# A change to a kernel

A Trainium2 kernel in raw Bass. Each change is traced through the code before it is run; then its result is given, and at the end why.

## The inputs

From the reference program:

~~~python
D_MODEL = 1024
BATCH = 1
SEQ = 1024
DEPTH = 1
DEC_BATCH = 8
DEC_SEQ = 8
PAST_LEN = 1024
PAGE_SIZE = 128
M_HEADS = 4
M_DQK = 128
M_DV = D_MODEL // M_HEADS
M_CHUNK = 64
A_HEADS = 16
A_KV = 4
A_HD = D_MODEL // A_HEADS
A_GROUP = A_HEADS // A_KV
WINDOW = 128
WIN_CACHE = min(WINDOW, PAST_LEN)
D_FF = 4 * D_MODEL
EPS = 1e-6
F_BIAS = 3.0
_SIZES = (M_HEADS * M_DQK, M_HEADS * M_DQK, M_HEADS * M_DV, M_HEADS * M_DV, M_HEADS, M_HEADS,
          A_HEADS * A_HD, A_KV * A_HD, A_KV * A_HD, D_MODEL, D_MODEL)
D_IN = 2 * M_HEADS * M_DQK + 2 * M_HEADS * M_DV + 2 * M_HEADS + A_HEADS * A_HD + 2 * A_KV * A_HD + 2 * D_MODEL
kernel_name = 'hybrid_mlstm_swa_sink_decoder_step'
_drawn_inputs = setup_inputs
def setup_inputs(seed: int = 0) -> dict:
    key = jax.random.key(seed)
    ks = jax.random.split(key, 20)
    nrm = lambda k, shape, scale: jax.random.normal(k, shape, jnp.float32) * scale
    b_i = nrm(ks[9], (DEPTH, M_HEADS), 0.1)
    b_f = F_BIAS + nrm(ks[10], (DEPTH, M_HEADS), 0.5)
    return {
        'x_prompt': nrm(ks[0], (BATCH, SEQ, D_MODEL), 1.0),
        'x_sample': nrm(ks[1], (DEC_BATCH, DEC_SEQ, D_MODEL), 1.0),
        'state_C': nrm(ks[2], (DEPTH, DEC_BATCH, M_HEADS, M_DQK, M_DV), 0.3),
        'state_n': nrm(ks[3], (DEPTH, DEC_BATCH, M_HEADS, M_DQK), 1.0),
        'state_m': jax.random.uniform(ks[4], (DEPTH, DEC_BATCH, M_HEADS), jnp.float32, -1.0, 1.0),
        'cache_k': nrm(ks[5], (DEPTH, DEC_BATCH, WIN_CACHE, A_KV, A_HD), 1.0),
        'cache_v': nrm(ks[6], (DEPTH, DEC_BATCH, WIN_CACHE, A_KV, A_HD), 1.0),
        'norm_attn': 1.0 + nrm(ks[7], (DEPTH, D_MODEL), 0.02),
        'w_in': nrm(ks[8], (DEPTH, D_MODEL, D_IN), D_MODEL ** -0.5),
        'b_gate': jnp.concatenate([b_i, b_f], axis=-1),
        'mlstm_norm': 1.0 + nrm(ks[11], (DEPTH, M_HEADS * M_DV), 0.02),
        'sinks': nrm(ks[12], (DEPTH, A_HEADS), 0.5),
        'w_out': nrm(ks[13], (DEPTH, D_MODEL, D_MODEL), D_MODEL ** -0.5),
        'norm_mlp': 1.0 + nrm(ks[14], (DEPTH, D_MODEL), 0.02),
        'w_up': nrm(ks[15], (DEPTH, D_MODEL, D_FF), D_MODEL ** -0.5),
        'w_down': nrm(ks[16], (DEPTH, D_FF, D_MODEL), D_FF ** -0.5),
        'norm_final': 1.0 + nrm(ks[17], (D_MODEL,), 0.02),
    }
def setup_inputs(seed=0):
    import zlib
    import numpy as np
    out = dict(_drawn_inputs(seed))
    spreads = {}
    factors = {'mlstm_norm': 21.572, 'sinks': 200.0, 'norm_mlp': 9.047, 'norm_final': 23.528}
    for name, (base, spread) in spreads.items():
        noise = np.random.default_rng([zlib.crc32(name.encode()), seed]).standard_normal(out[name].shape)
        drawn = base * np.exp(spread * noise) if base else spread * noise
        out[name] = __import__('jax').numpy.asarray(drawn.astype(out[name].dtype))
    for name, factor in factors.items():
        out[name] = (out[name] * factor).astype(out[name].dtype)
    return out
~~~

## The kernel

This version passes the check below. Parts that the changes do not touch are left out, as marked.

~~~python
from contextlib import ExitStack
import concourse.bass as bass
from concourse import mybir
F32 = mybir.dt.float32
F32R = mybir.dt.float32r
ALU = mybir.AluOpType
ACT = mybir.ActivationFunctionType
P = 128
D = 1024
SEQ = 1024
NSEQ = 8
DSEQ = 8
T = SEQ + NSEQ * DSEQ
NT = (T + P - 1) // P
KT = D // P
MH = 4
DK = 128
DV = 256
VA = DV + 1
HD = 64
NKV = 4
GRP = 4
# ... lines 23 to 25 left out
BIG = 1e30
C_MQ, C_MK, C_MV, C_MO = 0, 512, 1024, 2048
C_GATE = 3072
C_AQ = 3080
C_AK = 4104
C_AV = 4360
C_GA = 4616
C_GB = 5640
WCOLS = 256
BLK = KT * (WCOLS + 8)
CHUNKS = [(0, 384), (384, 384), (768, 320)]
QK_SCALE = float(DK) ** -0.5
ATT_SCALE = float(HD) ** -0.5
NG = FF // WCOLS
# ... lines 40 to 49 stand in the diff
BLOCKS = block_list()
NPROJ = len(BLOCKS) - 4
NATURAL = ("v", "av", "out")
def n_units(b):
    return NT if BLOCKS[b][0] in NATURAL else 2 * len(CHUNKS)
# ... lines 55 to 57 left out
B_MLP = len(BLOCKS)
RING = 3
UP_UNITS = 2 * len(CHUNKS)
DN_UNITS = 2 * NT
def units_of(first, last):
    return [(b, u) for b in range(first, last + 1) for u in range(n_units(b))]
def spread(units, slots):
    n, out, at = sum(slots), [], 0
    for k in range(len(slots)):
        upto = -(-len(units) * sum(slots[:k + 1]) // n)
        out.append(units[at:upto])
# ... lines 69 to 75 stand in the diff
        for _u in range(n_units(_b)):
            GATES[_b, _u] = len(GATES)
def layer_kernel(nc, x_prompt, x_sample, state_C, state_n, state_m, cache_k, cache_v, norm_attn, w_in, b_gate,
                 mlstm_norm, sinks, w_out, norm_mlp, w_up, w_down, norm_final,
                 y_prompt, y_sample, p_C, p_n, p_m, p_k, p_v, s_C, s_n, s_m, s_k, s_v):
# ... lines 81 to 89 left out
    gate_rows = nc.dram_tensor("gate_rows", (2, MH, T), F32, kind="Internal").ap()
    ends_dram = nc.dram_tensor("ends_dram", (MH, 16), F32, kind="Internal").ap()
    mask_dram = nc.dram_tensor("mask_dram", (DSEQ, NSEQ * 192), F32, kind="Internal").ap()
    ctx = ExitStack()
    with ctx:
# ... lines 95 to 101 left out
        bank = [ctx.enter_context(nc.psum_tensor(f"bank{n}", [P, 512], F32)) for n in range(8)]
        ident = sb("ident", [P, P])
# ... lines 104 to 119 left out
        sig = sb("sig", [P, 2, 384])
# ... lines 121 to 126 left out
        with s:
# ... lines 128 to 141 left out
            with ExitStack() as s2:
                a2 = scope_alloc(s2)
# ... lines 144 to 147 left out
                kwz = a2("kwz", [64, NSEQ, P])
                hjunk = a2("hjunk", [P, DV])
                wgt = a2("wgt", [P, 2, 2, P])
                qs = a2("qs", [P, 2, 2, P])
                kw = a2("kw", [P, 2, 2, P])
            a2 = a
            row_i = a2("row_i", [MH, T])
            row_f = a2("row_f", [MH, T])
            row_t = a2("row_t", [MH, T])
            row_b = a2("row_b", [MH, T])
            row_m = a2("row_m", [MH, T])
            row_x = a2("row_x", [MH, T])
            row_r = a2("row_r", [MH, T])
            q4 = a2("q4", [P, T])
        vaug = (vaug0, vaug1)
# ... lines 163 to 176 stand in the diff
                smask = a2("smask", [P, NSEQ, 192])
                kc = a2("kc", [P, 2, NKV * HD])
                vc = a2("vc", [P, 2, NKV * HD])
                kcT = a2("kcT", [P, 2, 2, P])
                sprob = a2("sprob", [P, 2, 192])
                spT = a2("spT", [P, 2, P])
                o2 = a2("o2", [P, P])
                qsmp = a2("qsmp", [P, 2, NSEQ, GRP, DSEQ])
                sst = a2("sst", [P, 2, 6])
                kout = a2("kout", [P, 2, NKV * HD])
        with ExitStack() as s:
            a = scope_alloc(s)
            x2 = a("x2", [P, NT, D])
            hid_hi = a("hid_hi", [P, 2, 2, T], F32R)
            hid_lo = a("hid_lo", [P, 2, 2, T], F32R)
# ... lines 192 to 201 left out
        consts = sem("consts")
# ... lines 203 to 209 left out
        free_a = sem("free_a")
# ... lines 211 to 214 left out
        pool_chain = sem("pool_chain")
# ... lines 216 to 244 left out
        ml_t = sem("ml_t")
# ... lines 246 to 251 left out
        cin_out = sem("cin_out")
        pc_out = sem("pc_out")
# ... lines 254 to 258 left out
        at_p0 = sem("at_p0")
        at_p1 = sem("at_p1")
        at_v = sem("at_v")
        at_o = sem("at_o")
# ... lines 263 to 298 left out
        def mq(p, hh, at):
            return hT[:, p * GRP + hh, at]
        def mk(p, hh, at):
            return hT[:, p * GRP + 2 + hh, at]
        def half_view(n, rows):
            return bank[n][:, :].rearrange("p (k t) -> p k t", t=P)[:, :, 0:rows]
        RAW_DMAS = [{"aq": 4, "mo": 4, "ga": 4, "gb": 4, "out": 4}.get(x[0], 1) for x in BLOCKS]
# ... lines 306 to 308 left out
        def by_group(v):
            return v.rearrange("t (g c) -> t g c", g=GRP)
        def cols(i):
            return slice(i * P, i * P + rows_of(i))
        def done_before(b):
            if b < NPROJ:
                return gemm_a, FIRST_UNIT[b + 1]
# ... lines 316 to 322 stand in the diff
        def _(sp):
            def load_block(b):
                kind = BLOCKS[b][0]
                if b >= 2:
# ... lines 327 to 333 left out
                elif kind in ("v", "mk", "mq", "av", "ak"):
                    c0 = {"v": C_MV, "mk": C_MK, "mq": C_MQ, "av": C_AV, "ak": C_AK}[kind]
                    c0 += WCOLS * (BLOCKS[b][1] if len(BLOCKS[b]) > 1 else 0)
                    sp.dma_start(r, w_in_k[:, :, c0:c0 + WCOLS]).then_inc(raw_in[b % 2], 16)
                elif kind == "out":
                    cq = BLOCKS[b][1]
                    src = w_out[0].rearrange("(p h g c) n -> h p c g n", p=2, h=2, g=GRP)
                    for h in range(2):
                        for p in range(2):
                            sp.dma_start(r[64 * h:64 * h + 64, GRP * p:GRP * p + GRP, :],
                                         src[h, p, :, :, cq * WCOLS:(cq + 1) * WCOLS]).then_inc(raw_in[b % 2], 16)
                else:
                    c0 = {"aq": C_AQ, "mo": C_MO, "ga": C_GA, "gb": C_GB}[kind]
                    _, p, gg = BLOCKS[b]
                    for h in range(2):
                        for g in range(2):
                            at = c0 + (2 * p + h) * 256 + (2 * gg + g) * HD
                            sp.dma_start(r[:, :, (2 * g + h) * HD:(2 * g + h + 1) * HD],
                                         w_in_k[:, :, at:at + HD]).then_inc(raw_in[b % 2], 16)
            def small(dst, src):
                sp.dma_start(dst, src, allow_slow_non_contiguous=True).then_inc(const_in, 16)
# ... lines 355 to 403 left out
            def load_cin(n):
                p, hh, half = n // 4, n // 2 % 2, n % 2
                h = 2 * p + hh
                if n >= 2:
                    sp.wait_ge(cin_out, 32 * 4 * p if n % 4 < 2 else 32 * (n - 1))
                sp.dma_start(Cin[:, half, :, 0:DV],
                             state_C[0, 4 * half:4 * half + 4, h].rearrange("b k v -> k b v")).then_inc(cin_in[half], 16)
                sp.dma_start(Cin[:, half, :, DV:VA],
                             state_n[0, 4 * half:4 * half + 4, h].rearrange("b k -> k b").unsqueeze(2),
                             allow_slow_non_contiguous=True).then_inc(cin_in[half], 16)
            def store_cin(n):
                p, hh, half = n // 4, n // 2 % 2, n % 2
                h = 2 * p + hh
                sp.wait_ge(ml_sc, 4 * (n + 1))
                sp.dma_start(s_C[0, 4 * half:4 * half + 4, h].rearrange("b k v -> k b v"),
                             Cin[:, half, :, 0:DV]).then_inc(cin_out, 16)
                sp.dma_start(s_n[0, 4 * half:4 * half + 4, h].rearrange("b k -> k b").unsqueeze(2),
                             Cin[:, half, :, DV:VA], allow_slow_non_contiguous=True).then_inc(cin_out, 16)
# ... lines 422 to 425 left out
            def mlstm(p):
# ... lines 427 to 439 left out
                sp.dma_start(p_C[0, 0, 2 * p:2 * p + 2].rearrange("h k v -> k h v"),
                             Cst[:, :, 0:DV]).then_inc(pc_out, 16)
                sp.dma_start(p_n[0, 0, 2 * p:2 * p + 2].rearrange("h k -> k h").unsqueeze(2),
                             Cst[:, :, DV:VA], allow_slow_non_contiguous=True).then_inc(pc_out, 16)
# ... lines 444 to 446 left out
                fill(FILL_ML[p][2 * NT - 2])
                for n in range(4 * p + 2, 4 * p + 4):
                    store_cin(n)
                fill(FILL_ML[p][2 * NT - 1])
# ... lines 451 to 458 stand in the diff
                for n in range(16):
                    sp.dma_start(smask[n * DSEQ:(n + 1) * DSEQ, :, :].rearrange("t b c -> t (b c)"),
                                 mask_dram).then_inc(mask_io, 16)
                fill(FILL_ATT[32])
                for s in range(NSEQ):
# ... lines 464 to 468 left out
                    if s >= 1:
                        fill(FILL_ATT[33 + 2 * (s - 1)])
                        fill(FILL_ATT[34 + 2 * (s - 1)])
                fill(FILL_ATT[47])
                fill(FILL_ATT[48])
                sp.wait_ge(ko_e, 2)
                sp.dma_start(p_k[0, 0].rearrange("t h d -> t (h d)"), kout[:, 0, :]).then_inc(out_dma, 16)
                sp.dma_start(p_v[0, 0].rearrange("t h d -> t (h d)"), avn[:, NT - 2, :]).then_inc(out_dma, 16)
                for s in range(NSEQ):
                    at = slice(s * DSEQ, (s + 1) * DSEQ)
                    sp.dma_start(s_k[0, s, WIN - DSEQ:].rearrange("t h d -> t (h d)"),
                                 kout[at, 1, :]).then_inc(out_dma, 16)
                    sp.dma_start(s_v[0, s, WIN - DSEQ:].rearrange("t h d -> t (h d)"),
                                 avn[at, NT - 1, :]).then_inc(out_dma, 16)
# ... lines 483 to 521 left out
            sp.wait_ge(pc_out, 64)
            sp.wait_ge(cin_out, 32 * 8)
# ... lines 524 to 527 left out
        def _(pe):
            def tr(out, in_, rows):
                return nc.tensor.transpose(out, in_, ident[0:rows, 0:rows])
# ... lines 531 to 543 left out
            def proj_unit(b, u):
                n = FIRST_UNIT[b] + u
                if n >= RING:
                    pe.wait_ge(free_a, n - RING + 1)
# ... lines 548 to 562 left out
            def gate_transposes():
                pe.wait_ge(free_a, NT)
# ... lines 565 to 621 left out
            def ml_sampled(p, hh):
# ... lines 623 to 631 left out
                for half in range(2):
                    pe.wait_ge(cin_in[half], 32 * (2 * p + hh + 1))
# ... lines 634 to 649 left out
            def ml_transposes(s):
# ... lines 651 to 658 left out
                last.then_inc(ml_t, 1)
            def mlstm(p):
                pe.wait_ge(free_a, FIRST_UNIT[4 * p + 4])
# ... lines 662 to 679 left out
                    fill(FILL_ML[p][2 * i + 1])
                ml_transposes(s0 + NT - 1)
            def at_scores(u):
                i, kv = divmod(u, NKV)
                p, half = divmod(kv, 2)
# ... lines 685 to 695 stand in the diff
                pe.wait_ge(at_p, u + 1)
                if u > NKV:
                    pe.wait_ge(at_p0, u - NKV)
                if u >= 1:
                    pe.wait_ge(at_p1, u)
                for kb in range(2 if i else 1):
                    kb = kb if i else 1
# ... lines 703 to 722 stand in the diff
                if b >= 1:
                    pe.wait_ge(sk_e, b)
                for p in range(2):
                    last = tr(bank[3][:, p * P:(p + 1) * P], kc[:, b % 2, p * P:(p + 1) * P], P)
                last.then_inc(sk_t, 1)
            def ss_scores(b):
                pe.wait_ge(sk_e, b + 1)
                pe.wait_ge(ss_q, 1)
                if b >= 1:
                    pe.wait_ge(ss_m, b)
                for kv in range(NKV):
                    p, half = divmod(kv, 2)
                    at = slice(64 * half, 64 * half + 64)
# ... lines 736 to 742 stand in the diff
                if b >= 1:
                    pe.wait_ge(ss_te, b)
                tr(bank[5][:, 0:P], sprob[:, b % 2, 0:P], P)
                tr(bank[5][0:64, P:2 * P], sprob[:, b % 2, P:192], P).then_inc(ss_t, 1)
            def ss_values(b):
# ... lines 748 to 751 left out
                nc.tensor.matmul(bank[6][:, 0:256], spT[0:64, 1, :], avn[0:64, NT - 1, :], start=False,
                                 stop=True).then_inc(ss_v, 1)
            def ss_outputs(b):
                pe.wait_ge(ss_o2, b + 1)
                if b >= 1:
                    pe.wait_ge(ss_o, b)
                tr(bank[7][:, 0:P], o2[:, :], P).then_inc(ss_ot, 1)
            def attention():
# ... lines 760 to 765 stand in the diff
                    if u + 1 < n:
# ... lines 767 to 779 stand in the diff
                for b in range(NSEQ):
                    if b + 1 < NSEQ:
                        ss_keys(b + 1)
                    if b >= 1:
                        ss_outputs(b - 1)
                    ss_transposes(b)
                    fill(FILL_ATT[n + 1 + 2 * b])
# ... lines 787 to 789 left out
                    fill(FILL_ATT[n + 2 + 2 * b])
# ... lines 791 to 796 left out
            pe.wait_ge(consts, 1)
# ... lines 798 to 834 left out
            def up(g, wait_b, slot, hslot):
                pe.wait_ge(w_lo_done, wait_b)
                for u in range(UP_UNITS):
                    tile, (c0, cn) = u // 3, CHUNKS[u % 3]
                    n = hslot * UP_UNITS + u
                    pe.wait_ge(free_a, g * UP_UNITS + (PROJ_UNITS + u - 3))
# ... lines 841 to 848 left out
            def down(g, wait_b, slot, hslot):
                pe.wait_ge(w_lo_done, wait_b)
                pe.wait_ge(lo_done, g * UP_UNITS + UP_UNITS)
                for i in range(NT):
                    for half in range(2):
                        d = hslot * DN_UNITS + 2 * i + half
                        pe.wait_ge(free_v, g * DN_UNITS + (OUT_UNITS + 2 * i + half - 3))
# ... lines 856 to 875 left out
        def _(act):
            chain = [0]
            def link(ins):
                chain[0] += 1
                ins.then_inc(act_chain, 1)
                act.wait_ge(act_chain, chain[0])
            def split(b):
                act.wait_ge(raw_in[b % 2], RAW_AT[b])
                n = block_cols(b)
                nc.scalar.activation(w_hi[:, b % 2, 0:n], raw[:, b % 2, 0:n], ACT.Copy).then_inc(w_hi_done, 1)
            def square(t, src, to):
# ... lines 887 to 889 left out
                ins = nc.scalar.activation(to[0:rows, :], src, ACT.Square,
                                           accum_out=stat[0:rows, t // NT, t % NT:t % NT + 1])
                ins.then_inc(norm_sq, 1)
            def round_x(t):
                i = t % NT
                for h in range(2):
# ... lines 896 to 899 left out
                    nc.scalar.activation(xT_hi[:, 4 * h:4 * h + 4, cols(i)], half_view(4 + n % 4, rows_of(i)),
                                         ACT.Copy).then_inc(norm_hi, 1)
            def read_unit(b, u):
                kind = BLOCKS[b][0]
                n = FIRST_UNIT[b] + u
                src = bank[n % RING]
                act.wait_ge(gemm_a, n + 1)
                if kind == "v":
                    r = rows_of(u)
                    off = 8 if b == 0 else 0
                    if b == 0:
                        nc.scalar.activation(gnat[0:r, u, :], src[0:r, 0:8], ACT.Copy)
# ... lines 912 to 914 left out
                    dst = vaug[BLOCKS[b][1] // 2][0:r, u, BLOCKS[b][1] % 2, 0:DV]
                    nc.scalar.activation(dst, src[0:r, off:off + DV], ACT.Copy).then_inc(free_a, 1)
                elif kind == "av":
                    r = rows_of(u)
# ... lines 919 to 936 stand in the diff
                    c0, cn = CHUNKS[u % 3]
# ... lines 938 to 944 stand in the diff
                    act.wait_ge(gate_tp, wait)
                    return nc.scalar.activation(dst[:, at:at + n], bank[b][0:MH, c:c + n], ACT.Identity,
                                                bias=bias[:, :])
                row(row_i, 0, 512, 4, 0, bias_i, 1).then_inc(gate_ev, 1)
# ... lines 949 to 954 left out
                link(nc.scalar.activation(row_t[:, :], row_f[:, :], ACT.Abs))
                link(nc.scalar.activation(row_t[:, :], row_t[:, :], ACT.Exp, scale=-1.0))
                nc.scalar.activation(row_t[:, :], row_t[:, :], ACT.Ln, bias=1.0).then_inc(gate_ln, 1)
            def gate_exps():
                act.wait_ge(gate_arg, 1)
                nc.scalar.activation(row_t[:, :], row_t[:, :], ACT.Exp).then_inc(gate_exp, 1)
                nc.scalar.activation(q4[64:64 + MH, :], row_m[:, :], ACT.Exp, scale=-1.0).then_inc(gate_exp, 1)
                nc.scalar.activation(q4[96:96 + MH, :], row_i[:, :], ACT.Exp).then_inc(gate_exp, 1)
            def ml_first(s):
# ... lines 964 to 972 left out
                for hh in range(2):
                    ins = nc.scalar.activation(kw[0:n, s % 2, hh, :], bank[4][0:n, hh * P:(hh + 1) * P], ACT.Copy,
                                               scale=nat[0:n, i, 3, 2 * p + hh:2 * p + hh + 1])
                ins.then_inc(ml_kw, 1)
                act.wait_ge(ml_wa, s + 1)
                nc.scalar.activation(wgt[0:n, s % 2, :, 0:n], wgt[0:n, s % 2, :, 0:n], ACT.Exp).then_inc(ml_we, 1)
            def ml_second(s):
# ... lines 980 to 982 left out
                for hh in range(2):
                    ins = nc.scalar.activation(small[0:n, s % 2, hh:hh + 1], bank[6 + hh][0:n, DV:VA], ACT.Abs)
                ins.then_inc(ml_ab, 1)
                act.wait_ge(ml_rc, s + 1)
                if s >= 2:
                    act.wait_ge(ml_t, s - 1)
                nc.scalar.activation(hh_b[0:n, s % 2, :, 0, :], by_group(bank[6][0:n, 0:DV]), ACT.Copy,
                                     scale=small[0:n, s % 2, 2:3]).then_inc(ml_h0, 1)
                for hh in range(2):
# ... lines 992 to 994 left out
                    ins = nc.scalar.activation(by_group(hjunk[0:n, :]), hh_b[0:n, s % 2, :, hh, :], ACT.Square,
                                               accum_out=small[0:n, s % 2, 4 + hh:5 + hh])
                    ins.then_inc(ml_ss, 1)
            def ml_third(s):
                p, i = divmod(s, S_PER)
                n = rows_of(i)
                act.wait_ge(ml_t, s + 1)
# ... lines 1002 to 1025 left out
            def at_exps(u):
                i = u // NKV
                lo = 0 if i else P
                act.wait_ge(at_m, u + 1)
                nc.scalar.activation(ast[:, u % 2, 3, :], ast[:, u % 2, 3, :], ACT.Exp)
                for g in range(GRP):
                    v = prob[:, u % 2, g, lo:]
                    ins = nc.scalar.activation(v, v, ACT.Exp, bias=ast[:, u % 2, 2, g:g + 1], scale=ATT_SCALE,
                                               accum_out=ast[:, u % 2, 4, g:g + 1])
                ins.then_inc(at_e, 1)
            def at_prev(u):
# ... lines 1037 to 1052 stand in the diff
                    act.wait_ge(ss_s, b - 1)
                nc.scalar.activation(kcT[:, b % 2, :, :], bank[3][:, 0:256].rearrange("c (p w) -> c p w", p=2),
                                     ACT.Copy).then_inc(sk_e, 1)
            def ss_exps(b):
                act.wait_ge(ss_m, b + 1)
                nc.scalar.activation(sst[:, b % 2, 3:4], sst[:, b % 2, 3:4], ACT.Exp)
                nc.scalar.activation(sprob[:, b % 2, :], sprob[:, b % 2, :], ACT.Exp, bias=sst[:, b % 2, 2:3],
                                     scale=ATT_SCALE, accum_out=sst[:, b % 2, 4:5]).then_inc(ss_e, 1)
            def ss_pT(b):
# ... lines 1062 to 1064 left out
                nc.scalar.activation(spT[:, 0, :], bank[5][:, 0:P], ACT.Copy)
                nc.scalar.activation(spT[0:64, 1, :], bank[5][0:64, P:2 * P], ACT.Copy).then_inc(ss_te, 1)
            def ss_out(b):
                act.wait_ge(ss_ot, b + 1)
                for half in range(2):
                    at = slice(64 * half, 64 * half + 64)
                    src = bank[7][at, 0:P].rearrange("c (p h r) -> c p h r", p=2, h=2)[:, :, half, :]
                    dst = aqT[at, :, SEQ + b * DSEQ:SEQ + (b + 1) * DSEQ]
                    for p in range(2):
                        ins = nc.scalar.activation(dst[:, p * GRP:(p + 1) * GRP, :],
                                                   src[:, p, :].rearrange("c (g t) -> c g t", g=GRP), ACT.Copy)
                ins.then_inc(ss_o, 1)
            def attention_act():
                n = 8 * NKV
                at_exps(0)
                for u in range(n):
                    at_prev(u)
# ... lines 1082 to 1088 stand in the diff
                fill(FILL_ATT[n])
                ss_keys(0)
                ss_exps(0)
                for b in range(NSEQ):
                    if b + 1 < NSEQ:
# ... lines 1094 to 1097 left out
                    fill(FILL_ATT[n + 1 + 2 * b])
                    if b + 1 < NSEQ:
                        ss_exps(b + 1)
                    fill(FILL_ATT[n + 2 + 2 * b])
# ... lines 1102 to 1130 left out
            for i in range(NT):
                nc.scalar.activation(xT_hi[:, :, cols(i)], hT[:, :, cols(i)], ACT.Copy).then_inc(mg_hi, 1)
# ... lines 1133 to 1135 left out
            def split_mlp(raw_n, slot):
                act.wait_ge(raw_in[slot], raw_n)
                n = KT * WCOLS
                nc.scalar.activation(w_hi[:, slot, 0:n], raw[:, slot, 0:n], ACT.Copy).then_inc(w_hi_done, 1)
# ... lines 1140 to 1148 left out
            def read_up(g, hslot, raw_n, slot):
                for u in range(UP_UNITS):
# ... lines 1151 to 1157 left out
                    nc.scalar.activation(relu[:, u % 2, 0:cn], bank[n % 4][:, 0:cn], ACT.Relu).then_inc(free_a, 1)
                    act.wait_ge(free_a, g * UP_UNITS + (PROJ_UNITS + u + 1))
# ... lines 1160 to 1176 left out
        def _(dve):
            chain = [0]
            def link(ins):
                chain[0] += 1
                ins.then_inc(dve_chain, 1)
                dve.wait_ge(dve_chain, chain[0])
# ... lines 1183 to 1187 left out
            def normalise(t, src, dst, wait_slot):
# ... lines 1189 to 1194 left out
            def norm_tile(t, src, dst):
# ... lines 1196 to 1198 left out
                normalise(t, src, dst, slot).then_inc(norm_xn, 1)
# ... lines 1200 to 1208 left out
            def gate_scans():
                dve.wait_ge(gate_ln, 1)
                dve.wait_ge(consts, 3)
# ... lines 1212 to 1214 left out
                for b in range(NSEQ):
                    at = slice(SEQ + b * DSEQ, SEQ + (b + 1) * DSEQ)
                    ins = nc.vector.tensor_tensor_scan(row_m[:, at], row_f[:, at], row_i[:, at], sm_rows[:, b:b + 1],
# ... lines 1218 to 1223 left out
                def spread(v, c, n):
                    return v.unsqueeze(2).broadcast_to([MH, c, n])
# ... lines 1226 to 1235 left out
            def gate_ends():
# ... lines 1237 to 1240 left out
                nc.vector.tensor_copy(m_out[:, NSEQ:NSEQ + 1], row_m[:, SEQ - 1:SEQ]).then_inc(gate_fin, 1)
            def gate_columns():
                dve.wait_ge(gate_q4, 3)
                for b, i0, k, r in ((4, 0, 4, P), (5, 4, 4, P), (6, 8, 1, 64)):
                    for q in range(4):
                        if q != 1:
                            src = bank[b][0:r, 0:k * P].rearrange("t (i q h) -> t i q h", q=4, h=32)[:, :, q, 0:MH]
                            ins = nc.vector.tensor_copy(nat[0:r, i0:i0 + k, q, :], src)
                ins.then_inc(gate_nat, 1)
            def ml_first(s):
# ... lines 1251 to 1255 left out
                if s == 0:
                    dve.wait_ge(gate_nat, 1)
                    dve.wait_ge(consts, 3)
                mask = causal if n == P else causal8
                for hh in range(2):
                    ins = nc.vector.scalar_tensor_tensor(wgt[0:n, s % 2, hh, 0:n], bc[0:n, s % 2, hh, 0:n],
                                                         nat[0:n, i, 0, 2 * p + hh:2 * p + hh + 1], mask[0:n, 0:n],
                                                         ALU.add, ALU.min)
                ins.then_inc(ml_wa, 1)
# ... lines 1265 to 1269 left out
            def ml_norm(s):
                n = rows_of(s % S_PER)
                dve.wait_ge(ml_rs, s + 1)
                for hh in range(2):
                    v = hh_b[0:n, s % 2, :, hh, :]
                    ins = nc.vector.tensor_scalar(v, v, small[0:n, s % 2, 6 + hh:7 + hh], None, ALU.mult)
                ins.then_inc(ml_hn, 1)
            def sampled_states(p, hh):
                for b in range(NSEQ):
                    dve.wait_ge(ml_su, (2 * p + hh) * NSEQ + b + 1)
                    v = Cin[:, b // 4, b % 4, :]
                    nc.vector.scalar_tensor_tensor(v, v, dec[:, 2 * p + hh, 8 + b:9 + b], bank[4 + b % 2][:, 0:VA],
                                                   ALU.mult, ALU.add).then_inc(ml_sc, 1)
            def ml_second(s):
# ... lines 1284 to 1288 left out
                ins = nc.vector.reciprocal(small[0:n, s % 2, 2:4], small[0:n, s % 2, 2:4])
                ins.then_inc(ml_rc, 1)
# ... lines 1291 to 1293 left out
                if i < NT - 1:
# ... lines 1295 to 1301 left out
                    for hh in range(2):
                        ins = nc.vector.scalar_tensor_tensor(Cst[:, hh, :], Cst[:, hh, :],
                                                             dec[:, 2 * p + hh, i:i + 1], bank[4 + hh][:, 0:VA],
                                                             ALU.mult, ALU.add)
                    ins.then_inc(ml_c, 1)
# ... lines 1307 to 1314 left out
            def mlstm_dve(p):
                s0 = p * S_PER
# ... lines 1317 to 1325 left out
                        fill(FILL_ML[p][2 * i])
                        ml_first(s + 1)
                    fill(FILL_ML[p][2 * i + 1])
            def at_mask(u):
                i, kv = divmod(u, NKV)
# ... lines 1331 to 1337 stand in the diff
                for g in range(GRP):
                    src = bank[3 + g // 2][:, (g % 2) * 256 + lo:(g % 2) * 256 + 256]
                    ins = nc.vector.tensor_tensor_reduce(out=prob[:, u % 2, g, lo:], in0=src, in1=amask[:, lo:],
                                                         scale=1.0, scalar=-BIG, op0=ALU.add, op1=ALU.max,
                                                         accum_out=st[:, 0, g:g + 1])
                link(ins)
                sk = sink_b[:, kv * GRP:(kv + 1) * GRP]
                link(nc.vector.scalar_tensor_tensor(st[:, 1, :], st[:, 0, :], ATT_SCALE, sk, ALU.mult, ALU.max))
                nc.vector.tensor_scalar(st[:, 2, :], st[:, 1, :], -1.0, None, ALU.mult)
                nc.vector.tensor_tensor(st[:, 3, :], sk, st[:, 1, :], ALU.subtract).then_inc(at_m, 1)
            def at_divide(u):
                lo = 0 if u >= NKV else P
                dve.wait_ge(at_e, u + 1)
                st = ast[:, u % 2]
                link(nc.vector.tensor_tensor(st[:, 5, :], st[:, 4, :], st[:, 3, :], ALU.add))
                link(nc.vector.reciprocal(st[:, 5, :], st[:, 5, :]))
                for g in range(GRP):
                    v = prob[:, u % 2, g, lo:]
                    ins = nc.vector.tensor_scalar(v, v, st[:, 5, g:g + 1], None, ALU.mult)
# ... lines 1357 to 1365 stand in the diff
                    dve.wait_ge(mask_io, 16 * 17)
                if b >= 2:
                    dve.wait_ge(ss_t, b - 1)
                st = sst[:, b % 2]
                link(nc.vector.tensor_tensor_reduce(out=sprob[:, b % 2, :], in0=bank[4][:, 0:192], in1=smask[:, b, :],
                                                    scale=1.0, scalar=-BIG, op0=ALU.add, op1=ALU.max,
                                                    accum_out=st[:, 0:1]))
                link(nc.vector.scalar_tensor_tensor(st[:, 1:2], st[:, 0:1], ATT_SCALE, sink_s[:, :], ALU.mult, ALU.max))
                nc.vector.tensor_scalar(st[:, 2:3], st[:, 1:2], -1.0, None, ALU.mult)
                nc.vector.tensor_tensor(st[:, 3:4], sink_s[:, :], st[:, 1:2], ALU.subtract).then_inc(ss_m, 1)
            def ss_divide(b):
                dve.wait_ge(ss_e, b + 1)
                st = sst[:, b % 2]
                link(nc.vector.tensor_tensor(st[:, 5:6], st[:, 4:5], st[:, 3:4], ALU.add))
                link(nc.vector.reciprocal(st[:, 5:6], st[:, 5:6]))
                v = sprob[:, b % 2, :]
                nc.vector.tensor_scalar(v, v, st[:, 5:6], None, ALU.mult).then_inc(ss_p, 1)
            def ss_gather(b):
# ... lines 1384 to 1386 left out
                if b == 0:
                    link(nc.vector.memset(o2[:, :], 0.0))
                for kv in range(NKV):
                    at = slice(32 * kv, 32 * kv + 32)
                    half = kv % 2
                    ins = nc.vector.tensor_copy(o2[at, 64 * half:64 * half + 64], bank[6][at, kv * HD:(kv + 1) * HD])
                ins.then_inc(ss_o2, 1)
# ... lines 1394 to 1406 stand in the diff
                                                .rearrange("c g (b t) -> c g b t", t=DSEQ))
                ins.then_inc(ss_q, 1)
                fill(FILL_ATT[n])
                ss_mask(0)
                ss_divide(0)
                for b in range(NSEQ):
                    fill(FILL_ATT[n + 1 + 2 * b])
# ... lines 1414 to 1417 left out
                    fill(FILL_ATT[n + 2 + 2 * b])
            def gated(b, u):
                kind, p, gg = BLOCKS[b]
                m = GATES[b, u]
                tile, (c0, cn) = u // 3, CHUNKS[u % 3]
                j = p * GRP + 2 * gg + tile
# ... lines 1424 to 1429 stand in the diff
                    dve.wait_ge(sg_use, m - 5)
                    nc.vector.tensor_tensor(h, h, g, ALU.mult).then_inc(sg_use, 1)
                else:
                    a = aqT[:, j, c0:c0 + cn]
                    dve.wait_ge(sg_use, 48)
                    link(nc.vector.tensor_tensor(a, a, g, ALU.mult))
                    nc.vector.tensor_tensor(h, h, a, ALU.add).then_inc(sg_use, 1)
# ... lines 1437 to 1468 left out
            for cq in range(4):
                for i in range(NT):
# ... lines 1471 to 1478 left out
                    nc.vector.tensor_tensor(v, bank[m % 4][0:r, 0:WCOLS], v, ALU.add).then_inc(free_v, 1)
# ... lines 1480 to 1492 left out
            def hidden(g, hslot, count, slot):
                for u in range(UP_UNITS):
                    tile, (c0, cn) = u // 3, CHUNKS[u % 3]
                    dve.wait_ge(free_a, g * UP_UNITS + (PROJ_UNITS + u + 1))
# ... lines 1497 to 1505 left out
            def accumulate(g, hslot, i):
                for half in range(2):
                    r = rows_of(i)
                    d = hslot * DN_UNITS + 2 * i + half
                    dve.wait_ge(gemm_v, g * DN_UNITS + (OUT_UNITS + 2 * i + half + 1))
                    v = x2[0:r, i, half * 512:half * 512 + 512]
                    nc.vector.tensor_tensor(v, bank[4 + d % 4][0:r, :], v, ALU.add).then_inc(free_v, 1)
# ... lines 1513 to 1537 left out
        def _(pool):
            chain = [0]
            def link(ins):
                chain[0] += 1
                ins.then_inc(pool_chain, 1)
                pool.wait_ge(pool_chain, chain[0])
            def keep_where(t, pattern, base, ch, op, fill):
                return nc.gpsimd.affine_select(out=t, in_=t, compare_op=op, fill=fill, base=base, pattern=pattern,
                                               channel_multiplier=ch)
            nc.gpsimd.memset(neghalf[:, :], -0.5)
            link(nc.gpsimd.memset(ident[:, :], 0.0))
            keep_where(ident[:, :], [[-1, P]], 0, 1, ALU.not_equal, 1.0).then_inc(consts, 1)
# ... lines 1550 to 1570 left out
            nc.gpsimd.memset(q4[:, :], 0.0).then_inc(consts, 1)
            link(nc.gpsimd.memset(row_r[:, :], 1.0))
            nc.gpsimd.memset(row_r[:, 0:SEQ:P], 0.0)
            nc.gpsimd.memset(row_r[:, SEQ:T:DSEQ], 0.0).then_inc(consts, 1)
            def ml_query(s):
# ... lines 1576 to 1578 left out
                if i == 0:
                    pool.wait_ge(free_a, FIRST_UNIT[4 * p + 4])
# ... lines 1581 to 1586 left out
                for hh in range(2):
                    dst = qz[:, hh, :].rearrange("c (b x) -> c b x", x=72)[:, :, 0:DSEQ]
                    ins = nc.gpsimd.tensor_tensor(dst, mq(p, hh, cols(i)).rearrange("c (b t) -> c b t", t=DSEQ),
                                                  bc[:, s % 2, 2 + hh, 0:n].rearrange("c (b t) -> c b t", t=DSEQ),
                                                  ALU.mult)
                ins.then_inc(ml_qs, 1)
# ... lines 1593 to 1611 left out
            for p in range(2):
                if p:
                    pool.wait_ge(pc_out, 32)
                    nc.gpsimd.memset(Cst[:, :, :], 0.0).then_inc(ml_cl, 1)
                s0 = p * S_PER
                ml_query(s0)
                for s in range(s0, s0 + S_PER):
                    if s + 1 < s0 + S_PER:
                        ml_query(s + 1)
                    if s == s0 + NT - 2:
                        ml_keys(s + 1, 0)
                    if s == s0 + NT - 1:
                        ml_keys(s, 1)
                    ml_rms(s)
            pool.wait_ge(cin_out, 32 * 8)
# ... lines 1627 to 1637 stand in the diff
            keep_where(old, [[0, NSEQ], [1, P]], -1, -1, ALU.is_ge, -BIG)
            link(keep_where(new, [[0, NSEQ], [0, NSEQ], [-1, DSEQ]], 0, 1, ALU.is_ge, -BIG))
            keep_where(new, [[1, NSEQ], [-1, NSEQ], [0, DSEQ]], 0, 0, ALU.is_equal, -BIG).then_inc(mask_made, 1)
            for t in range(NT, 3 * NT):
                rms(t)
_INS = ["x_prompt", "x_sample", "state_C", "state_n", "state_m", "cache_k", "cache_v", "norm_attn", "w_in", "b_gate",
        "mlstm_norm", "sinks", "w_out", "norm_mlp", "w_up", "w_down", "norm_final"]
_OUTS = [(1, SEQ, D), (NSEQ, DSEQ, D), (1, 1, MH, DK, DV), (1, 1, MH, DK), (1, 1, MH),
         (1, 1, WIN, NKV, HD), (1, 1, WIN, NKV, HD), (1, NSEQ, MH, DK, DV), (1, NSEQ, MH, DK), (1, NSEQ, MH),
         (1, NSEQ, WIN, NKV, HD), (1, NSEQ, WIN, NKV, HD)]
# ... lines 1648 to 1663 left out
~~~

## The check

Each version is built for the chip and then run in the instruction-level simulator with its race detector on. The run must end, and the outputs must be finite and agree with the reference within bounds. A version can fail by a data race, a semaphore race, a deadlock, NaN or inf, wrong values, a read of memory that it has not written, or a refusal by the build. The simulator fills memory that was never written with NaN and refuses most reads of bytes that still belong to an earlier tile.

## Change 1, to the kernel above

~~~diff
--- before.py
+++ after.py
@@ -40,10 +40,10 @@
 def rows_of(i):
     return P if i < NT - 1 else T - P * (NT - 1)
 def block_list():
-    out = [("v", 0), ("v", 1), ("mk", 0), ("mq", 0), ("v", 2), ("v", 3), ("mk", 1), ("mq", 1), ("av",), ("ak",)]
-    out += [(kind, 0, 0) for kind in ("mo", "ga")]
-    out += [("aq", p, gg) for p in range(2) for gg in range(2)]
-    out += [(kind, p, gg) for p, gg in ((0, 1), (1, 0), (1, 1)) for kind in ("mo", "ga")]
+    out = [("v", 0), ("v", 1), ("mk", 0), ("mq", 0), ("v", 2), ("v", 3), ("mk", 1), ("mq", 1)]
+    out += [("av",), ("mo", 0, 0), ("ga", 0, 0), ("mo", 0, 1)]
+    out += [("ak",)] + [("aq", p, gg) for p in range(2) for gg in range(2)]
+    out += [("ga", 0, 1)] + [(kind, 1, gg) for gg in range(2) for kind in ("mo", "ga")]
     out += [("gb", p, gg) for p in range(2) for gg in range(2)]
     out += [("out", cq) for cq in range(4)]
     return out
@@ -69,7 +69,7 @@
         at = upto
     return out
 FILL_ML = [spread(units_of(4, 7), [2, 1] * NT), spread(units_of(8, 11), [2, 1] * NT)]
-FILL_ATT = spread(units_of(16, 21), [3] * 32 + [20] + [3] * 16)
+FILL_ATT = spread(units_of(17, 21), [3] * 32 + [20] + [3] * 16)
 GATES = {}
 for _b in range(NPROJ):
     if BLOCKS[_b][0] in ("mo", "ga", "gb"):
@@ -163,14 +163,14 @@
         with ExitStack() as s:
             a = scope_alloc(s)
             a("under_hT", [P, KT, T])
-            akT = a("akT", [P, 2, T])
             avn = a("avn", [P, NT, NKV * HD])
+            akz = a("akz", [P, NKV, T])
             aqT = a("aqT", [P, KT, T])
             with ExitStack() as s2:
                 a2 = scope_alloc(s2)
                 amask = a2("amask", [P, 2 * P])
                 prob = a2("prob", [P, 2, GRP, 2 * P])
-                pT = a2("pT", [P, 2, GRP * P])
+                pT = a2("pT", [P, 2, 2, GRP * P])
                 ast = a2("ast", [P, 2, 6, GRP])
             with ExitStack() as s2:
                 a2 = scope_alloc(s2)
@@ -316,7 +316,7 @@
             return gemm_v, NT * (b - NPROJ + 1)
         S_PER = NT
         ML_BLOCKS = ((4, 7), (8, 11))
-        AQ_BLOCKS = (12, 15)
+        AQ_BLOCKS = (12, 16)
         GB_BLOCKS = (22, 25)
         block = ctx.enter_context(nc.Block())
         @block.sync
@@ -451,8 +451,8 @@
             def attention():
                 for u in range(8 * NKV):
                     fill(FILL_ATT[u])
-                sp.wait_ge(at_v, 8 * NKV)
-                sp.wait_ge(at_o, 8 * NKV)
+                sp.wait_ge(at_v, 4 * NKV)
+                sp.wait_ge(at_o, 4 * NKV)
                 sp.wait_ge(mask_made, 1)
                 sp.dma_start(mask_dram, smask[0:DSEQ, :, :].rearrange("t b c -> t (b c)")).then_inc(mask_io, 16)
                 sp.wait_ge(mask_io, 16)
@@ -685,11 +685,10 @@
                 lo = 0 if i else P
                 if u >= 1:
                     pe.wait_ge(at_m, u)
-                at = slice(64 * half, 64 * half + 64)
                 for g in range(GRP):
                     out = bank[3 + g // 2][:, (g % 2) * 256 + lo:(g % 2) * 256 + 256]
-                    last = nc.tensor.matmul(out, aqT[at, p * GRP + g, cols(i)],
-                                            akT[at, p, (i - 1) * P + lo:(i + 1) * P], start=True, stop=True)
+                    last = nc.tensor.matmul(out, aqT[:, p * GRP + g, cols(i)],
+                                            akz[:, kv, (i - 1) * P + lo:(i + 1) * P], start=True, stop=True)
                 last.then_inc(at_s, 1)
             def at_transposes(u):
                 i, kv = divmod(u, NKV)
@@ -703,20 +702,21 @@
                     for g in range(GRP):
                         last = tr(bank[5 + kb][:, g * P:(g + 1) * P], prob[:, u % 2, g, kb * P:(kb + 1) * P], P)
                 last.then_inc(at_t, 1)
-            def at_values(u):
-                i, kv = divmod(u, NKV)
-                half = kv % 2
-                if u >= 1:
-                    pe.wait_ge(at_o, u)
-                out = bank[7][64 * half:64 * half + 64, :]
-                for kb in range(2):
-                    if kb:
-                        pe.wait_ge(at_p1, u + 1)
-                    elif i:
-                        pe.wait_ge(at_p0, u + 1 - NKV)
-                    if kb or i:
-                        last = nc.tensor.matmul(out, avn[:, i - 1 + kb, kv * HD:(kv + 1) * HD], pT[:, kb, :],
-                                                start=(kb == 0 or i == 0), stop=(kb == 1))
+            def at_values(pair):
+                i, p = divmod(pair, 2)
+                if pair >= 1:
+                    pe.wait_ge(at_o, pair)
+                for half in range(2):
+                    u, kv = 2 * pair + half, 2 * p + half
+                    for kb in range(2):
+                        if kb:
+                            pe.wait_ge(at_p1, u + 1)
+                        elif i:
+                            pe.wait_ge(at_p0, u + 1 - NKV)
+                        if kb or i:
+                            last = nc.tensor.matmul(bank[7][64 * half:64 * half + 64, :],
+                                                    avn[:, i - 1 + kb, kv * HD:(kv + 1) * HD], pT[:, half, kb, :],
+                                                    start=(kb == 0 or i == 0), stop=(kb == 1))
                 last.then_inc(at_v, 1)
             def ss_keys(b):
                 pe.wait_ge(kc_in[b % 2], 32 * (b // 2 + 1))
@@ -736,7 +736,7 @@
                     q = qsmp[at, p, b, :, :].rearrange("c g t -> c (g t)")
                     out = bank[4][32 * kv:32 * kv + 32, :]
                     nc.tensor.matmul(out[:, 0:P], q, kcT[at, b % 2, p, :], start=True, stop=True)
-                    last = nc.tensor.matmul(out[:, P:192], q, akT[at, p, SEQ:T], start=True, stop=True)
+                    last = nc.tensor.matmul(out[:, P:192], q, akz[at, kv, SEQ:T], start=True, stop=True)
                 last.then_inc(ss_s, 1)
             def ss_transposes(b):
                 pe.wait_ge(ss_p, b + 1)
@@ -760,6 +760,7 @@
                 pe.wait_ge(free_a, FIRST_UNIT[AQ_BLOCKS[1] + 1])
                 pe.wait_ge(ml_te, 2 * S_PER)
                 pe.wait_ge(ml_sc, 4 * NSEQ)
+                pe.wait_ge(consts, 4)
                 n = 8 * NKV
                 at_scores(0)
                 for u in range(n):
@@ -767,13 +768,16 @@
                         at_scores(u + 1)
                     at_transposes(u)
                     fill(FILL_ATT[u])
-                    at_values(u)
+                    if u % 2:
+                        at_values(u // 2)
                 for x, i in enumerate((NT - 2, NT - 1)):
-                    for p in range(2):
-                        last = tr(bank[5 + x][0:rows_of(i), p * P:(p + 1) * P], akT[:, p, cols(i)], P)
+                    for kv in range(NKV):
+                        at = slice(64 * (kv % 2), 64 * (kv % 2) + 64)
+                        last = nc.tensor.transpose(bank[5 + x][0:rows_of(i), kv * HD:(kv + 1) * HD],
+                                                   akz[at, kv, cols(i)], ident[at, at])
                     last.then_inc(ko_t, 1)
                 fill(FILL_ATT[n])
-                pe.wait_ge(at_o, n)
+                pe.wait_ge(at_o, n // 2)
                 pe.wait_ge(ko_e, 2)
                 ss_keys(0)
                 ss_scores(0)
@@ -919,18 +923,23 @@
                     if u == 0:
                         act.wait_ge(ml_su, 2 * NSEQ)
                     nc.scalar.activation(avn[0:r, u, :], src[0:r, 0:WCOLS], ACT.Copy).then_inc(free_a, 1)
-                elif kind in ("mk", "mq", "ak", "aq"):
+                elif kind == "ak":
+                    tile, (c0, cn) = u // 3, CHUNKS[u % 3]
+                    if u == 0:
+                        act.wait_ge(cin_out, 32 * 8)
+                        act.wait_ge(pc_out, 64)
+                        act.wait_ge(ml_t, 2 * S_PER)
+                    for half in range(2):
+                        at = slice(64 * half, 64 * half + 64)
+                        ins = nc.scalar.activation(akz[at, 2 * tile + half, c0:c0 + cn], src[at, 0:cn], ACT.Copy)
+                    ins.then_inc(free_a, 1)
+                elif kind in ("mk", "mq", "aq"):
                     tile, (c0, cn) = u // 3, CHUNKS[u % 3]
                     if kind == "aq":
-                        if b == AQ_BLOCKS[0] and u == 0:
-                            act.wait_ge(cin_out, 32 * 8)
-                            act.wait_ge(pc_out, 64)
-                            act.wait_ge(ml_t, 2 * S_PER)
                         j = BLOCKS[b][1] * GRP + 2 * BLOCKS[b][2] + tile
                         dst = aqT[:, j, c0:c0 + cn]
                     else:
-                        at = slice(c0, c0 + cn)
-                        dst = akT[:, tile, at] if kind == "ak" else (mk if kind == "mk" else mq)(BLOCKS[b][1], tile, at)
+                        dst = (mk if kind == "mk" else mq)(BLOCKS[b][1], tile, slice(c0, c0 + cn))
                     nc.scalar.activation(dst, src[:, 0:cn], ACT.Copy,
                                          scale=QK_SCALE if kind == "mq" else 1.0).then_inc(free_a, 1)
                 else:
@@ -938,7 +947,7 @@
                     m = GATES[b, u]
                     if m >= 2:
                         act.wait_ge(sg_use, m - 1)
-                    nc.scalar.activation(sig[:, m % 2, 0:cn], src[:, 0:cn], ACT.Sigmoid).then_inc(free_a, 1)
+                    nc.scalar.activation(sig[:, m % 2, 0:cn], src[:, 0:cn], ACT.Exp, scale=-1.0).then_inc(free_a, 1)
             def gate_rows_act():
                 act.wait_ge(const_in, 16 * 9)
                 def row(dst, at, n, b, c, bias, wait):
@@ -1037,16 +1046,12 @@
                 if u < NKV:
                     return
                 act.wait_ge(at_t, u + 1)
-                act.wait_ge(at_v, u)
-                nc.scalar.activation(pT[:, 0, :], bank[5][:, :], ACT.Copy).then_inc(at_p0, 1)
-            def at_out(u):
-                i, kv = divmod(u, NKV)
-                p, half = divmod(kv, 2)
-                at = slice(64 * half, 64 * half + 64)
-                act.wait_ge(at_v, u + 1)
-                nc.scalar.activation(aqT[at, p * GRP:(p + 1) * GRP, cols(i)],
-                                     bank[7][at, :].rearrange("c (g t) -> c g t", g=GRP),
-                                     ACT.Copy).then_inc(at_o, 1)
+                act.wait_ge(at_v, u // 2)
+                nc.scalar.activation(pT[:, u % 2, 0, :], bank[5][:, :], ACT.Copy).then_inc(at_p0, 1)
+            def at_out(pair):
+                i, p = divmod(pair, 2)
+                act.wait_ge(at_v, pair + 1)
+                nc.scalar.activation(aqT[:, p * GRP:(p + 1) * GRP, cols(i)], half_view(7, P), ACT.Copy).then_inc(at_o, 1)
             def ss_keys(b):
                 act.wait_ge(sk_t, b + 1)
                 if b >= 2:
@@ -1082,7 +1087,8 @@
                     if u + 1 < n:
                         at_exps(u + 1)
                     fill(FILL_ATT[u])
-                    at_out(u)
+                    if u % 2:
+                        at_out(u // 2)
                 act.wait_ge(ko_t, 2)
                 nc.scalar.activation(kout[:, 0, :], bank[5][:, 0:256], ACT.Copy).then_inc(ko_e, 1)
                 nc.scalar.activation(kout[0:64, 1, :], bank[6][0:64, 0:256], ACT.Copy).then_inc(ko_e, 1)
@@ -1331,7 +1337,7 @@
                 lo = 0 if i else P
                 dve.wait_ge(at_s, u + 1)
                 if u == 0:
-                    dve.wait_ge(consts, 6)
+                    dve.wait_ge(consts, 5)
                 if u >= 2:
                     dve.wait_ge(at_t, u - 1)
                 st = ast[:, u % 2]
@@ -1357,9 +1363,9 @@
                 ins.then_inc(at_p, 1)
             def at_own(u):
                 dve.wait_ge(at_t, u + 1)
-                if u >= 1:
-                    dve.wait_ge(at_v, u)
-                nc.vector.tensor_copy(pT[:, 1, :], bank[6][:, :]).then_inc(at_p1, 1)
+                if u >= 2:
+                    dve.wait_ge(at_v, u // 2)
+                nc.vector.tensor_copy(pT[:, u % 2, 1, :], bank[6][:, :]).then_inc(at_p1, 1)
             def ss_mask(b):
                 dve.wait_ge(ss_s, b + 1)
                 if b == 0:
@@ -1394,13 +1400,15 @@
             def attention_dve():
                 n = 8 * NKV
                 at_mask(0)
+                at_divide(0)
                 for u in range(n):
-                    at_divide(u)
                     if u + 1 < n:
                         at_mask(u + 1)
                     at_own(u)
+                    if u + 1 < n:
+                        at_divide(u + 1)
                     fill(FILL_ATT[u])
-                dve.wait_ge(at_v, n)
+                dve.wait_ge(at_v, n // 2)
                 for p in range(2):
                     ins = nc.vector.tensor_copy(qsmp[:, p, :, :, :].rearrange("c b g t -> c g b t"),
                                                 aqT[:, p * GRP:(p + 1) * GRP, SEQ:T]
@@ -1424,6 +1432,8 @@
                 dve.wait_ge(free_a, FIRST_UNIT[b] + u + 1)
                 h = hT[:, j, c0:c0 + cn]
                 g = sig[:, m % 2, 0:cn]
+                link(nc.vector.tensor_scalar(g, g, 1.0, None, ALU.add))
+                link(nc.vector.reciprocal(g, g))
                 if kind == "mo":
                     nc.vector.scalar_tensor_tensor(h, h, mnorm[:, j:j + 1], g, ALU.mult, ALU.mult).then_inc(sg_use, 1)
                 elif kind == "ga":
@@ -1627,11 +1637,14 @@
             pool.wait_ge(pc_out, 64)
             pool.wait_ge(ml_hn, 2 * S_PER)
             pool.wait_ge(ml_t, 2 * S_PER)
+            for kv in range(NKV):
+                ins = nc.gpsimd.memset(akz[64 * (1 - kv % 2):64 * (1 - kv % 2) + 64, kv, :], 0.0)
+            ins.then_inc(consts, 1)
             link(nc.gpsimd.memset(amask[:, :], 0.0))
-            keep_where(amask[:, 0:P], [[1, P]], -1, -1, ALU.is_ge, -BIG).then_inc(consts, 2)
+            keep_where(amask[:, 0:P], [[1, P]], -1, -1, ALU.is_ge, -BIG)
             keep_where(amask[:, P:2 * P], [[-1, P]], 0, 1, ALU.is_ge, -BIG).then_inc(consts, 1)
-            pool.wait_ge(at_v, 8 * NKV)
-            pool.wait_ge(at_o, 8 * NKV)
+            pool.wait_ge(at_v, 4 * NKV)
+            pool.wait_ge(at_o, 4 * NKV)
             link(nc.gpsimd.memset(smask[0:DSEQ, :, :], 0.0))
             old = smask[0:DSEQ, :, 0:P]
             new = smask[0:DSEQ, :, P:192].rearrange("t b (c u) -> t b c u", u=DSEQ)
~~~

### Trace

1. The hunks in order.
- `block_list`: block 8 `av`, 9 `mo00`, 10 `ga00`, 11 `mo01`, 12 `ak`, 13–16 `aq`, 17 `ga01`, 18–21 `mo`/`ga`, 22–25 `gb`.
- `FILL_ATT` covers blocks 17–21.
- `akT` gives way to `akz [P, NKV, T]`, placed after `avn`; `pT` gains a `half` axis.
- `AQ_BLOCKS = (12, 16)`.
- SP and Pool: `at_v`, `at_o` thresholds 32 → 16.
- `at_scores`: 128-partition matmuls on `akz`, banks 3, 4.
- `at_values(pair)`: both halves into bank 7, one `at_v` per pair.
- `ss_scores` reads `akz[at, kv]`.
- PE gains `wait_ge(consts, 4)`; `kout` transposes become four 64-partition ones into banks 5, 6.
- ACT: new `ak` branch carrying three waits; `Sigmoid` becomes `Exp(scale=-1)`; `at_out` works per pair, and the `at_v` wait of `at_prev` counts pairs.
- DVE: `consts` 6 → 5, `at_own` waits, `at_divide` moved, `1+g` and reciprocal in `gated`.
- Pool: four `akz` memsets; `consts` increments rearranged.

2. Block counts. Blocks 0–25 are projections, so `NPROJ` is 26 and `GB_BLOCKS` stands. Gate order is `mo00, ga00, mo01, ga01, ...` as before, 6 units each; 8 blocks give 48 ahead of `gb`, matching `wait_ge(sg_use, 48)`. `FILL_ML[1]` holds blocks 8–11: 9 + 18 = 27 units. The `ga` wait `sg_use >= m - 5` at m = 6 needs `mo00` unit 0, which precedes it on DVE.

3. Are `mo00`, `ga00`, `mo01` too early? They modify `hT[:, j]` with j = 0..3, the p = 0 outputs, during `mlstm(1)`, which uses `hT[:, 4..7]`. `mo01` formerly ran in attention and now takes the last six units of `FILL_ML[1]`. `ml_third` of p = 0 writes those columns on ACT, ahead of the ACT instruction whose `free_a` increment `gated` waits for. The body of `ml_third` is left out.

4. `consts`. Printed increments: `ident` (1), `q4` and `row_r` (1 each); DVE waits for 3 in `gate_scans`. The old tail added 2 + 1 to reach 6, so the base is 3. The new tail: last `akz` memset gives 4, last `keep_where` gives 5. PE waits 4, DVE waits 5. All increments come from Pool in one sequence, so both waits can be met and each by one increment. Three memsets and the first `keep_where` carry no increment and rest on a later Pool completion; the skill page "GPSIMD Engine Reference" gives completion as all eight cores done with each core in FIFO order, so the later increment covers them.

5. Who writes `akz`? For kv, ACT writes partitions `64*(kv%2)..+64` over chunks 0–384, 384–768, 768–1088 (u = 0..5, tile = u // 3). Pool zeroes the other 64 partitions over all T. The two sets are disjoint and together complete. PE reads after `free_a >= FIRST_UNIT[17]` and `consts >= 4`. `akz` lies over mLSTM scope bytes: ACT waits `cin_out >= 256`, `pc_out >= 64`, `ml_t >= 18`; Pool waits those plus `ml_hn`. The `aq` writes at block 13 follow these waits on the ACT queue. `avn` moves down to where `akT` began and grows no larger (9216 bytes against 8704); its wait is `ml_su >= 16`. `akT` was written behind that same wait, and the old `avn` covered the remainder. The allocations beneath are left out, so the space total cannot be formed; growth is 8704 bytes; the 4096 more for `pT` stay within the scope that shares its bytes with the larger one of `smask` to `kout`.

6. Scores. The contraction now includes the other half of `aqT` times zeros. That half must be finite: all `aq` blocks are written first, and `at_out(pair)` overwrites `aqT[:, p*4.., cols(i)]` only after `at_v >= pair+1`, which PE raises after the scores of u = 2·pair and 2·pair+1. Values are unchanged.

7. `pT` and bank 7. u = 0: `at_own` writes `pT[:,0,1]`; u = 1: `pT[:,1,1]`; `at_values(0)` follows. u = 2 overwrites slot 0 after `at_v >= 1`. u = 31 waits `at_v >= 15`, slot 1 last read by pair 14. `at_prev(4)` waits `at_v >= 2`. Halves write partitions 0–63 and 64–127, different quadrants, each with its own `start`. `at_out(pair-1)` is cleared by `at_o >= pair`. Final counts are 16 each, matching SP, Pool, DVE and PE.

8. Deadlock? DVE order for u: `at_mask(u+1)`, `at_own(u)`, `at_divide(u+1)`, fill. `at_divide(u+1)` needs `at_e >= u+2`; ACT runs `at_prev(u)` (needs `at_t >= u+1`, `at_v >= u//2`, both issued by PE before its fill) and then `at_exps(u+1)`. Neither depends on DVE's fill of u. PE fill needs ACT reads, which need `sg_use` from earlier units; those sit in DVE's same or earlier fill. No cycle forms. Slot `prob[(u+1)%2]` is protected by `at_t >= u` in `at_mask`.

9. The gate values. `Exp(-x)` with x near unit normal stays finite; `1/(1+e^-x)` is the sigmoid. In-place writes to `sig` slot m%2 precede the `sg_use` increment that ACT waits on at m+2, and `link` orders the two DVE steps.

10. The `kout` transposes. For each x, kv = 0..3 alternate operands at partitions 0–63, 64–127, 0–63, 64–127, and all four write `bank[5+x][0:rows, kv*64:(kv+1)*64]`: the same bank, the same partitions, with no wait between them. The skill page "TensorE: Matmul & The Clock Gate" says the row tile follows the operands' start partition and that different row groups run concurrently, so these are row tiles 0 and 64. The skill page "PSUM — Partial Sum Buffer" states that different row tiles must not access one bank at the same time, that software must synchronise them, and that two such writes into one bank × quadrant raise the collision error at 4 or more fp32 columns. Here each writes 64 columns, on quadrants 0–3 for x = 0 and 0–1 for x = 1. Disjoint columns do not help, and queue order does not separate them. The old code used 128-partition transposes, one row tile. In `ss_scores` the row tiles also alternate, but each kv writes its own quadrant `32*kv`. The new loop is an unsynchronised bank conflict.

11. The same loop against earlier readers. Bank 5 was last read by `at_prev(31)` and bank 6 by `at_own(31)`. `at_values(15)` waits `at_p0 >= 28` and `at_p1 >= 32`; `at_prev` increments for u = 4..31 total 28. Those reads are complete before the transposes issue. Operands are legal: `akz[at]` and `ident[at, at]` both start at 0 or 64, and the diagonal block is an identity.

12. Weighing. Counts, coverage of `akz` and the pair pipeline close. Space and the aliasing under `avn` and `akz` rest on omitted lines and are possible only. The fault shown by printed lines is step 10, reached on every run after the 32 attention units: back-to-back transposes from row tiles 0 and 64 into one bank and quadrant. The forecast is a PSUM bank conflict reported as a data race; a pass would need the detector to ignore PE-against-PE row tiles.

Verdict before the run: it fails with a data race (chance of passing: 30 in 100).

### Result

The version failed with a data race.

~~~text
RaceCondition: Serialization hazard (Pool instruction with Q7 core 0 writing SBUF partitions 64-79 then Pool instruction with Q7 core 4 writing SBUF partitions 64-79): the earlier instruction is Pool instruction #106 and engine Pool is only synchronized with Pool instructions through #103 when the current instruction issues; two Q7 cores both reading, or both writing, the same 16 SBUF partitions at the same time can corrupt data and hang the Pool engine (seen on trn2 hardware). Make the Pool engine wait for the earlier instruction's completion before it issues the current one.
Earlier instruction:
I-13044 :  PL Memset out=[dt.float32@akz_set+280704:[[4352, 64], [1, 1088]]] mode=Const constant=0 
Current instruction:
I-13046 :  PL Memset out=[dt.float32@amask_set:[[256, 128], [1, 256]]] mode=Const constant=0  update:S[pool_chain]++1
~~~

## Trying a fix

The message names two Pool writes. The earlier, #106, is the `akz` memset for kv = 2: 280704 = 64 × 4352 + 2 × 1088, so it starts at partition 64. Cores are counted from the operand's start partition, so core 0 takes partitions 64-79. The current one is the `amask` memset, which starts at partition 0 and gives those partitions to core 4. Pool is synchronized only through #103: the change's four `akz` memsets stand directly ahead of `link(nc.gpsimd.memset(amask[:, :], 0.0))`, and the last one's `consts` increment is not awaited by Pool. The kv = 0 memset has the same clash; kv = 1 and 3 start at 0 and share the cores of `amask`. A repair needs one Pool wait between loop and `amask`. Printed increments make the count 4 after kv = 3, likely with none left out. Between the four memsets no core clash exists.

~~~diff
--- before.py
+++ after.py
@@ -1641,4 +1641,5 @@
                 ins = nc.gpsimd.memset(akz[64 * (1 - kv % 2):64 * (1 - kv % 2) + 64, kv, :], 0.0)
             ins.then_inc(consts, 1)
+            pool.wait_ge(consts, 4)
             link(nc.gpsimd.memset(amask[:, :], 0.0))
             keep_where(amask[:, 0:P], [[1, P]], -1, -1, ALU.is_ge, -BIG)
~~~

With `pool.wait_ge(consts, 4)`, the kv = 3 memset has completed on all eight cores, and each core's order covers kv = 0 to 2, before `amask` starts. The increment is issued ahead of the wait, so no deadlock or space cost arises, and the fifth increment now follows the four that PE counts. The main risk is the conflict of step 10, row tiles 0 and 64 writing banks 5 and 6, which the early Pool stop may have hidden. Chance of passing: 48 in 100.

The patched version failed with a data race.

~~~text
PsumBankConflict: PSUM bank conflict (core 0): PE WRITE(bank5) and the earlier PE WRITE(bank5) both use PSUM bank 5, partitions 0-31, and nothing orders them: the earlier instruction is PE instruction #4072 and engine PE is only synchronized with PE instructions through #4067. PSUM collision: two Tensor Engine matmuls from different row tiles (stationary operands at SBUF partitions 0 and 64, tiling mode 64x128) write the same PSUM bank quadrant (partitions 0-127 and 0-127) without ordering. The PE array runs different row tiles of one tiling mode concurrently; on trn2 this is NRT error 1004 (PSUM_COLLISION) at 4 or more fp32 columns per matmul and silently wrong sums at 1-2 columns. Order the two with a semaphore wait, or put them on different banks. (neuron-cc's scheduler fences such pairs, in a pass concourse does not run; Tile serializes the accesses to each PSUM bank.)
[cut]
~~~

### A second try, on top of the first

The first fault is gone; a second one that it hid now shows, the one that step 10 of the trace found. The conflict is in bank 5, between two PE writes with stationary operands at partitions 0 and 64, and PE is synchronized only through #4067 while the earlier write is #4072. The `kout` loop takes `akz[at, kv, cols(i)]` with `at` starting at 0, 64, 0, 64, and all four transposes for x = 0 write 128 partitions of bank 5 with no wait between them. For x = 1 the same slip stands in bank 6, on 64 partitions. A repair can use one row tile for all of them, or a wait at each switch. The full 128 partitions of `akz` give one tile: against `ident[:, at]` the zeroed half adds nothing, and the 64 output columns stay the same.

~~~diff
--- before.py
+++ after.py
@@ -774,6 +774,6 @@
                     for kv in range(NKV):
                         at = slice(64 * (kv % 2), 64 * (kv % 2) + 64)
-                        last = nc.tensor.transpose(bank[5 + x][0:rows_of(i), kv * HD:(kv + 1) * HD],
-                                                   akz[at, kv, cols(i)], ident[at, at])
+                        last = nc.tensor.matmul(bank[5 + x][0:rows_of(i), kv * HD:(kv + 1) * HD],
+                                                akz[:, kv, cols(i)], ident[:, at], start=True, stop=True)
                     last.then_inc(ko_t, 1)
                 fill(FILL_ATT[n])
~~~

Every product now starts at partition 0, so banks 5 and 6 each see one row tile. Each `start=True` clears only written-bits, and no sum stays open in either bank. The zeros are in place since PE waits `consts >= 4`, and counts and space stay as they were. What remains is a further hidden fault in the sampled steps or gates, or a rounding of `kout` by the fp32 product; both weigh little against the closed steps 5 to 9. Chance of passing: 82 in 100.

The patched version passed the check.

The last run confirms that one row tile for the `kout` products clears the conflict; the run of the first try shows that the Pool wait clears the first race. The `kout` hunk ran only together with that wait. Both cure their faults, in the simulator and not on a chip. Given up are the overlap of the last `akz` memset with the `amask` memset, and transposes, now fp32 products. The count of 4 assumed that no `consts` increment stands in left-out lines. The runs bear it out: with a smaller count the wait could not be met, and with a larger one it could pass before the memsets end.

## Why change 1 failed

Two rules decide the case. The first comes from the message: two Q7 cores must not both read, or both write, the same 16 SBUF partitions at once, even in different tensors. The Trainium skill ("GPSIMD Engine Reference") states that consecutive Pool instructions are no barrier between cores, and `link` waits only after its own instruction. Before the change, the `amask` memset directly followed the `pool.wait_ge` lines, with no `akz` memsets between.

The second rule is that TensorE writes from different row tiles of one tiling mode into one PSUM bank and quadrant need a wait or an explicit drain between them, whatever their columns; queue order is not enough. The Trainium skill ("PSUM — Partial Sum Buffer") gives it, and the second run's message repeats it.

The first message says that the core overlap can corrupt data and hang the Pool engine, as seen on trn2 hardware. By the second, the bank conflict is error 1004 at this width. A chip could meet either with the changed version (not run).

The trace in hindsight. The verdict had the right outcome, but the fault reported first was another one. The conflict of step 10 is real: it showed once the Pool race was mended. Step 12 took it for the deciding fault, while the Pool memsets run before those transposes.

Step 4 examined the unlinked memsets for completion only and missed that two cores can overlap on the same partitions.

Step 5 is false on "grows no larger (9216 bytes against 8704)": `avn` is 512 bytes larger than `akT`.

Steps 3, 4 (base of 3) and 5 rested on left-out lines. The build accepted the space. The patched version keeps the layout, and its pass clears the aliasing under `avn` and `akz` in the simulator only.

To carry over. When a change adds consecutive GpSimd instructions that start at different partitions (0 and 64 here) and both read, or both write, some of the same partitions, check that Pool waits for the earlier one's completion before issuing the later one, even when the tensors differ. An increment on the last instruction does not order an engine that waits neither for it nor for a signal behind it, and the Q7 cores need a wait or an explicit drain on Pool itself. A first race can hide a second: check TensorE writes from different row tiles into one bank and quadrant as well.
